# A change to a kernel

A Trainium2 kernel in Tile. Each change is traced through the code before it is run; then its result is given, and at the end why.

## The inputs

From the reference program:

~~~python
D_MODEL = 1024
BATCH = 1
SEQ = 256
DEPTH = 2
HEAD_DIM = 64
A_Q_HEADS = 8
A_KV_HEADS = 2
A_BLOCK = 128
WINDOW = 128
ROPE_THETA = 10000.0
B_HEADS = 8
GRID_W = 64
NA_MAX_KH = 8
NA_KW = 16
NA_QBLOCK_W = 16
NA_SPAN_W = 2 * NA_KW
A_Q_DIM = A_Q_HEADS * HEAD_DIM
A_KV_DIM = A_KV_HEADS * HEAD_DIM
B_DIM = B_HEADS * HEAD_DIM
ATTN_IN = A_Q_DIM + 2 * A_KV_DIM + 3 * B_DIM
ATTN_OUT = A_Q_DIM + B_DIM
SSM_D_INNER = 2 * D_MODEL
SSM_HEAD_DIM = 64
SSM_HEADS = SSM_D_INNER // SSM_HEAD_DIM
SSM_GROUPS = 8
SSM_STATE = 128
SSM_CONV = 5
SSM_CHUNK = 128
SSM_CONV_DIM = SSM_D_INNER + 2 * SSM_GROUPS * SSM_STATE
SSM_IN = SSM_D_INNER + SSM_CONV_DIM + 2 * SSM_HEADS
D_FF = 4 * D_MODEL
DN_ALPHA = (2 * DEPTH) ** 0.25
DN_BETA = (8 * DEPTH) ** -0.25
LN_EPS = 1e-5
RMS_EPS = 1e-5
NEG_INF = -1e30
N_ATTN_LAYERS = (DEPTH + 1) // 2
N_SSM_LAYERS = DEPTH // 2
EPS = 1e-6
BLOCK_Q = 128
RET_HEADS = 4
RET_DK = 64
RET_DV = 128
RET_CHUNK = 128
FOX_HEADS = 4
FOX_DH = 128
MLA_HEADS = 4
def setup_inputs(seed=0):
    out = dict(first_inputs(seed))
    for name, value in second_inputs(seed + 1).items():
        if name != "x":
            out[name + "_2"] = value
    return out
def setup_inputs(seed=0):
    import zlib
    import numpy as np
    out = dict(_drawn_inputs(seed))
    spreads = {}
    factors = {'attn_sink': 8.0,
     'attn_rpb': 5.934,
     'ssm_conv_b': 3.34,
     'ssm_D': 3.925,
     'mla_q_norm_g_2': 8.0,
     'mla_kv_norm_g_2': 5.379,
     'gate_b_2': 8.0,
     'router_grp_b_2': 5.941,
     'router_exp_b_2': 8.0}
    for name, (base, spread) in spreads.items():
        noise = np.random.default_rng([zlib.crc32(name.encode()), seed]).standard_normal(out[name].shape)
        drawn = base * np.exp(spread * noise) if base else spread * noise
        out[name] = __import__('jax').numpy.asarray(drawn.astype(out[name].dtype))
    for name, factor in factors.items():
        out[name] = (out[name] * factor).astype(out[name].dtype)
    return out
~~~

## The kernel

This version passes the check below. Parts that the changes do not touch are left out, as marked.

~~~python
import math
from contextlib import ExitStack, nullcontext
import numpy as np
import concourse.bass as bass
import concourse.tile as tile
from concourse import mybir
F32 = mybir.dt.float32
FR = mybir.dt.float32r
I32 = mybir.dt.int32
AF = mybir.ActivationFunctionType
OP = mybir.AluOpType
PSUM = bass.MemoryType.PSUM
T, D, DEPTH = 256, 1024, 2
AHEAD = 60
ALPHA = (2 * DEPTH) ** 0.25
NEG = -1e30
def f32(a):
    return a.bitcast(F32)
class Job:
    def __init__(self, src, nk, ncol, nsplit):
        self.src, self.nk, self.ncol, self.nsplit = src, nk, ncol, nsplit
        self.raw = None
class Half:
    def __init__(self, job, i):
        self.job, self.i = job, i
        self.hi = self.lo = None
def rows(w, k0, nk, c0, ncol, nsplit=2):
    src = w[k0 * 128:(k0 + nk) * 128, c0:c0 + ncol].rearrange("(k p) n -> p k n", p=128)
    return Job(src, nk, ncol, nsplit)
def cols(w, nk, parts, nsplit=2):
    src = [w[0:nk * 128, c0:c0 + n].rearrange("(k p) n -> p k n", p=128) for c0, n in parts]
    return Job(src, nk, sum(n for _, n in parts), nsplit)
class Stream:
    def __init__(self, K, raw_bufs, split_bufs, lag=0):
        self.K, self.RB, self.RS, self.lag = K, raw_bufs, split_bufs, lag
# ... lines 36 to 42 stand in the diff
            for i in range(j.nsplit):
                self.halves.append(Half(j, i))
    def _dmas(self):
        while self.n_dma < len(self.jobs) and self.live < self.RB:
            j = self.jobs[self.n_dma]
            raw = self.K.ring.tile([128, 2048], F32, name="raw", tag="raw", bufs=self.RB)
            j.raw = raw[:, :j.nk * j.ncol].rearrange("p (k n) -> p k n", k=j.nk)
            if isinstance(j.src, list):
                c = 0
                for a in j.src:
                    n = a.shape[2]
                    self.K.nc.sync.dma_start(j.raw[:, :, c:c + n], a)
                    c += n
            else:
                self.K.nc.sync.dma_start(j.raw, j.src)
            self.live += 1
            self.n_dma += 1
    def _split(self):
        h = self.halves[self.n_split]
        j = h.job
        nc = self.K.nc
        size = j.nk * j.ncol // j.nsplit
        hi = self.K.ring.tile([128, 1024], FR, name="hi", tag="hi", bufs=self.RS)
# ... lines 66 to 72 stand in the diff
            h.hi = hi[:, :size].rearrange("p (k n) -> p k n", k=kk)
            h.lo = lo[:, :size].rearrange("p (k n) -> p k n", k=kk)
        else:
            h.hi, h.lo = hi[:, None, :size], lo[:, None, :size]
        self.n_split += 1
        if h.i == j.nsplit - 1:
            self.live -= 1
    def pump(self, lag=None):
        lag = self.lag if lag is None else lag
        self._dmas()
        while self.n_split < len(self.halves) and self.n_split < self.n_done + self.RS - lag:
            if self.halves[self.n_split].job.raw is None:
                break
            self._split()
            self._dmas()
    def get(self, n):
        while self.n_split < self.n_taken + n:
            self._dmas()
            assert self.n_split < self.n_done + self.RS
            self._split()
        g = self.halves[self.n_taken:self.n_taken + n]
        self.n_taken += n
        self.pump()
        return g
    def done(self, n):
        self.n_done += n
        self.pump()
class Kern:
    def __init__(self, ctx, tc, ins, raw_bufs=4, split_bufs=8):
        self.ctx, self.tc, self.nc, self.I = ctx, tc, tc.nc, ins
        self.ring = ctx.enter_context(tc.tile_pool(name="ring", bufs=1, reuse_waits="tile"))
        self.cst = ctx.enter_context(tc.tile_pool(name="cst", bufs=1, reuse_waits="tile"))
        self.xp = ctx.enter_context(tc.tile_pool(name="xp", bufs=1, reuse_waits="tile"))
        self.rp = ctx.enter_context(tc.tile_pool(name="rows", bufs=1, reuse_waits="tile"))
        self.tp = ctx.enter_context(tc.tile_pool(name="tail", bufs=1, reuse_waits="tile"))
        self.ps = ctx.enter_context(tc.tile_pool(name="ps", bufs=1, space=PSUM))
        self.ready = {}
        self.last = None
        self.ws = Stream(self, raw_bufs, split_bufs)
        self.sides = []
    def side(self, gen, per_tick=1.0):
        self.sides.append([gen, per_tick, 0.0])
    def tick(self):
        for s in list(self.sides):
            s[2] += s[1]
            while s[2] >= 1.0:
                s[2] -= 1.0
                try:
                    next(s[0])
                except StopIteration:
                    self.sides.remove(s)
                    break
    def drain(self):
        while self.sides:
            for s in list(self.sides):
                try:
                    next(s[0])
                except StopIteration:
                    self.sides.remove(s)
    def acc(self):
        return self.ps.tile([128, 512], F32, name="acc", tag="acc", bufs=4)
    def acc2(self):
        return self.pb([128, 512], tag="pb2")
    def pb(self, shape, tag="pb", bufs=2):
        n = int(np.prod(shape[1:]))
        t = self.ps.tile([128, 512], F32, name=tag, tag=tag, bufs=bufs)[:shape[0], :n]
        if len(shape) == 3:
            t = t.rearrange("p (a b) -> p a b", a=shape[1])
        elif len(shape) == 4:
            t = t.rearrange("p (a b c) -> p a b c", a=shape[1], b=shape[2])
        return t
    def mm3(self, P, ah, al, bh, bl, start, stop):
        nc = self.nc
        nc.tensor.matmul(P, ah, bh, start=start, stop=False)
        nc.tensor.matmul(P, ah, bl, start=False, stop=False)
        nc.tensor.matmul(P, al, bh, start=False, stop=stop)
# ... lines 149 to 163 left out
    def dense_a(self, xT, nh, Ps, k0=0, start=True, stop=True, toks=(0, 1), view=None, ticks=True):
        k = k0
        for i in range(nh):
            h, = self.ws.get(1)
            self.a_half(h, xT, k, Ps, toks, start and i == 0, stop and i == nh - 1, view)
            k += h.hi.shape[1]
            self.ws.done(1)
            if ticks:
                self.tick()
    def dense_a_skew(self, xT, nh, Ps, k0, start, after, before=None, hold=False):
        hs = self.ws.get(nh)
        for t in range(2):
            if before is not None:
                before(t)
            for c in range(len(Ps[t])):
                k = k0
                for i, h in enumerate(hs):
# ... lines 181 to 186 left out
        elif r is None:
            self.ws.done(nh)
        else:
            self.last = r
            with self.tc.issue_after(r):
                self.ws.done(nh)
# ... lines 193 to 202 left out
    def b_halves(self, xT, hs, Ps, k):
        for i, h in enumerate(hs):
            self.b_half(h, xT, k, Ps, i == 0, i == len(hs) - 1)
            k += h.hi.shape[1]
    def dense_b(self, xT, nh, Ps, k0=0, ticks=True):
        k = k0
        for i in range(nh):
            h, = self.ws.get(1)
            self.b_half(h, xT, k, Ps, i == 0, i == nh - 1)
            k += h.hi.shape[1]
            self.ws.done(1)
            if ticks:
                self.tick()
    def tsplit(self, src, dst, tok, k0, nk, scale=None):
        nc = self.nc
        dh, dl = dst
        ts = slice(tok * 128, tok * 128 + 128)
        for c in range(0, nk, 4):
# ... lines 221 to 225 left out
            if scale is None:
                nc.scalar.activation(dh[:, o, ts], P, AF.Copy)
                nc.vector.tensor_tensor(dl[:, o, ts], P, f32(dh[:, o, ts]), OP.subtract)
            else:
                nc.scalar.activation(dh[:, o, ts], P, AF.Copy, scale=scale)
                nc.vector.scalar_tensor_tensor(dl[:, o, ts], P, scale, f32(dh[:, o, ts]), op0=OP.mult, op1=OP.subtract)
    def pair(self, pool, nk, name, bufs=None, n=T):
# ... lines 233 to 235 left out
        return self.tc.high_priority(offset=n) if t == 0 else nullcontext()
    def place(self, pool, *tags):
        for name, kb, bufs, dt in tags:
            pool.tile([128, int(kb * 256)], dt, name=name, tag=name, bufs=bufs)
    def load_row(self, pool, src, n, name, tag=None, eng=None):
        t = pool.tile([128, n], F32, name=name, tag=tag or name)
        (eng or self.nc.sync).dma_start(t, bass.AP(tensor=src.tensor, offset=src.offset, ap=[[0, 128], [1, n]]))
        return t
    def row(self, src):
        t = self.rp.tile([128, D], F32, name="row", tag="row", bufs=3)
# ... lines 246 to 255 left out
    def rstd(self, var, eps, name="rstd"):
# ... lines 257 to 260 left out
        self.pow = nc.gpsimd.tensor_tensor(r[:, :n], r[:, :n], self.mhalf[:, :n], OP.pow).ins
        return r
    def layer_norm_tok(self, tok, P, g, b):
        nc = self.nc
        y = self.x[:, tok]
# ... lines 266 to 273 left out
        for c in range(2):
            s = slice(c * 512, c * 512 + 512)
            nc.vector.scalar_tensor_tensor(y[:, s], y[:, s], ag[:, 0:1], g[:, s], op0=OP.subtract, op1=OP.mult)
            i = nc.vector.scalar_tensor_tensor(y[:, s], y[:, s], r[:, 0:1], b[:, s], op0=OP.mult, op1=OP.add)
        return i.ins
# ... lines 279 to 293 left out
    c["slot"] = np.broadcast_to(np.tile(np.arange(1, 65), 2)[None], (128, 128))
# ... lines 295 to 309 left out
def np_dmask():
    lg = np.log1p(-np.exp2(-5.0 - np.arange(4)))
    m, n = np.arange(128)[:, None], np.arange(256)[None, :]
    d = np.where(n >= m, np.exp(lg[:, None, None] * np.maximum(n - m, 0)), 0.0) * 0.125
# ... lines 314 to 339 left out
def rope(K, pool, dst, src, tok, nh, cos, sin, tag="rope"):
# ... lines 341 to 345 left out
    nc.vector.tensor_tensor(dst[:, :, 0:32], a[:, :, 0:32], b[:, :, 32:64], OP.add)
    nc.vector.tensor_tensor(dst[:, :, 32:64], a[:, :, 32:64], b[:, :, 0:32], OP.add)
def softmax_heads(K, pool, heads, scale, o_dst):
    nc = K.nc
    pend = []
    def scores(h):
        qk, bias, sink, v = heads[h]
        S = K.pb([128, 2, 256], tag="pb2", bufs=2)
# ... lines 354 to 371 left out
    def trans(s):
        PT = K.pb([128, 2, 2, 128])
        for kb in range(2):
            for qt in range(2):
                nc.tensor.transpose(PT[:, kb, qt], s[:, qt, kb * 128:kb * 128 + 128], K.ident)
        pT = pool.tile([128, 2, 2, 128], F32, name="smT", tag="smT", bufs=2)
        nc.scalar.activation(pT, PT, AF.Copy)
# ... lines 379 to 399 left out
def attn_layer(K):
    nc, tc, I, ws = K.nc, K.tc, K.I, K.ws
    with ExitStack() as ctx:
# ... lines 403 to 415 left out
        Pq = [[K.acc()], [K.acc()]]
# ... lines 417 to 423 left out
        Ps = [[K.acc()[:, :256]], [K.acc()[:, :256]]]
# ... lines 425 to 433 left out
        def side_a():
# ... lines 435 to 445 left out
            for h in range(8):
                gq, r = divmod(h, 4)
                ps = slice(gq * 64, gq * 64 + 64)
                heads.append(([(qaT[ps, r], kaT[ps])], win.rearrange("p (t k) -> p t k", t=2),
# ... lines 450 to 455 left out
        for dst, sc in ((qbT, 0.125), (kbT, 1.0)):
            P2 = [K.acc().rearrange("p (a b) -> p a b", a=2) for _ in range(2)]
            K.dense_b(xT, 4, [(P2[f // 2][:, f % 2], f * 128, f % 2 == 0) for f in range(4)])
            for f in range(2):
                nc.scalar.activation(dst[:, 2 * f:2 * f + 2], P2[f], AF.Copy, scale=sc)
        Ps = [[K.acc()], [K.acc()]]
# ... lines 462 to 465 left out
        def side_b():
            heads = []
            for h in range(8):
# ... lines 469 to 472 left out
                heads.append(([(qbT[ps, h // 2], kbT[ps, h // 2])], nab[:, h % 2], None, vb[:, :, h * 64:h * 64 + 64]))
# ... lines 474 to 479 left out
        A = [[K.acc(), K.acc()] for t in range(2)]
# ... lines 481 to 486 left out
def mlp_layer(K, l):
    nc, tc, I, ws = K.nc, K.tc, K.I, K.ws
    with ExitStack() as ctx:
# ... lines 490 to 492 left out
        A = [[K.acc(), K.acc()] for t in range(2)]
        hTs = {}
        def hid(f):
            hT = K.tail_pair() if f % 2 else K.pair(p, 4, "hT")
            P2 = [K.pb([128, 2, 256]), K.pb([128, 2, 256], tag="pb2")]
            K.dense_b(xT, 4, [(P2[i // 2][:, i % 2], i * 128, i % 2 == 0) for i in range(4)])
            for c in range(2):
# ... lines 500 to 503 left out
                nc.scalar.activation(hT[0][:, cs], r, AF.Square)
                nc.vector.tensor_tensor(q, r, r, OP.mult)
                nc.vector.tensor_tensor(hT[1][:, cs], q, f32(hT[0][:, cs]), OP.subtract)
            hTs[f] = hT
        hTs[0] = K.pair(p, 4, "hT")
        Ph = [[K.pb([128, 512], tag="pb2")] for _ in range(2)]
# ... lines 510 to 526 left out
        K.ready[0, 0] = [K.row(K.mod[0][1:2]), None]
    K.dense_a_skew(hTs[7], 4, A, 0, False, lambda t: K.layer_norm_tok(t, A[t], g, b))
def ssm_jobs(I):
# ... lines 530 to 532 left out
    for g in range(8):
        j += [rows(w, 0, 8, 2048 + g * 256, 256), cols(w, 8, [(4096 + g * 128, 128), (5120 + g * 128, 128)])]
        if g < 6:
            j.append(z(g + 2))
    return j + [rows(wo, k, 2, 0, 1024) for k in range(0, 16, 2)]
def log1p_exp(K, pool, v, n, name, tag=None):
# ... lines 539 to 554 left out
def ssm_layer(K):
    nc, tc, I, ws = K.nc, K.tc, K.I, K.ws
    with ExitStack() as ctx:
# ... lines 558 to 574 left out
        def z_tiles():
            zss.append(p.tile([128, 2, 256], F32, name="zs", tag="zs", bufs=3))
            return [[K.acc()[:, :256]], [K.acc()[:, :256]]]
        hs = ws.get(4)
        Pz = [z_tiles(), z_tiles()]
        for t in range(2):
            with K.early(t, AHEAD):
                K.tsplit(K.x[:, t], xT, t, 0, 8)
            for i, h in enumerate(hs):
                K.a_half(h, xT, i % 2 * 4, Pz[i // 2], (t,), i % 2 == 0, i % 2 == 1)
                if t == 1:
                    ws.done(1)
# ... lines 587 to 589 left out
        P = K.pb([128, 192])
# ... lines 591 to 596 left out
        P = K.acc()[:, :256]
# ... lines 598 to 600 left out
        P = K.pb([128, 2, 64])
# ... lines 602 to 611 left out
        P = K.pb([128, 3, 2, 32])
# ... lines 613 to 620 left out
        for t in range(2):
            nc.vector.tensor_tensor(wo[:, t], L[:, 2, t], L[:, t, t], OP.subtract)
# ... lines 623 to 629 left out
        nc.vector.tensor_tensor(Ls[:, :, 64:128], Lf, f32(Ls[:, :, 0:64]), OP.subtract)
        P = K.pb([128, 2, 128])
# ... lines 632 to 636 left out
        def conv(dst, P, c, pool_eng):
# ... lines 638 to 644 left out
            acc = p.tile([128, 256], F32, name="ca", tag="ca", bufs=3)
            nc.scalar.activation(acc, P, AF.Identity, scale=w(2), bias=bias)
            for j, d, e in ((0, slice(2, 256), slice(0, 254)), (1, slice(1, 256), slice(0, 255)),
                            (3, slice(0, 255), slice(1, 256)), (4, slice(0, 254), slice(2, 256))):
                if pool_eng:
# ... lines 650 to 652 left out
                    nc.gpsimd.tensor_tensor(acc[:, d], acc[:, d], tmp[:, :n], OP.add)
                else:
                    nc.vector.scalar_tensor_tensor(acc[:, d], u[:, e], w(j), acc[:, d], op0=OP.mult, op1=OP.add)
            th = p.tile([128, 256], F32, name="cth", tag="cth", bufs=2)
            nc.scalar.activation(th, acc, AF.Tanh, scale=0.5)
            nc.vector.scalar_tensor_tensor(dst, th, 1.0, acc, op0=OP.add, op1=OP.mult)
        def core(g, BT, CT, xsT, zs):
# ... lines 660 to 687 left out
            for d in range(2):
                for r in range(0, 4, 2):
                    R = K.pb([128, 2, 256], tag="pb2")
# ... lines 691 to 713 left out
            Y = K.pb([128, 2, 4, 64])
            for t in range(2):
                for h in range(4):
                    for d in range(2):
                        nc.tensor.matmul(Y[:, t, h], E[d][:, h, t], xw[:, d, t, h], start=(d == 0), stop=(d == 1))
            nc.vector.tensor_tensor(y, y, Y, OP.add)
# ... lines 720 to 728 left out
        for g in range(8):
            xsT = p.tile([128, 2, 256], F32, name="xsT", tag="xsT", bufs=2)
            P = K.acc().rearrange("p (a b) -> p a b", a=2)
# ... lines 732 to 736 left out
            P = K.acc().rearrange("p (a b) -> p a b", a=2)
# ... lines 738 to 746 left out
        A = [[K.acc(), K.acc()] for t in range(2)]
# ... lines 748 to 760 left out
def ada(K, p, l):
    nc, I = K.nc, K.I
    last = K.last
    loads, ws = [(j, k) for j in range(6) for k in range(8)], {}
    nxt = [0]
    def load():
        if nxt[0] < len(loads):
            j, k = loads[nxt[0]]
            w = ws[j, k] = p.tile([128, D], F32, name="adaw", tag="adaw", bufs=4)
# ... lines 770 to 773 left out
    for j in range(6):
        acc = p.tile([128, D], F32, name="adac", tag="adac", bufs=2)
        row = p.tile([128, D], F32, name="adar", tag="adar", bufs=1)
# ... lines 777 to 780 left out
        for k in range(8):
            w = ws.pop((j, k))
            with nullcontext() if last is None or j > 1 else K.tc.issue_after(last):
                if k == 0:
                    nc.vector.tensor_scalar(acc, w, K.cact[:, k:k + 1], None, op0=OP.mult)
                else:
                    nc.vector.scalar_tensor_tensor(acc, w, K.cact[:, k:k + 1], acc, op0=OP.mult, op1=OP.add)
            load()
            yield
        for c in range(2):
            P = K.acc2()
            nc.tensor.matmul(P[0:1], K.c["ones"][:, 0:1], acc[:, c * 512:c * 512 + 512], start=True, stop=True)
            nc.vector.tensor_tensor(row[0:1, c * 512:c * 512 + 512], P[0:1], row[0:1, c * 512:c * 512 + 512], OP.add)
        if j in (1, 4):
            nc.vector.scalar_tensor_tensor(row[0:1], row[0:1], 1.0, gain[0:1], op0=OP.add, op1=OP.mult)
        nc.sync.dma_start(K.mod[l][j:j + 1], row[0:1])
        yield
def ada_alone(K):
    with ExitStack() as ctx:
        p = ctx.enter_context(K.tc.tile_pool(name="adap", bufs=1, reuse_waits="tile"))
        for l in range(2):
            for _ in ada(K, p, l):
                pass
def setup2(K, p):
    nc, I = K.nc, K.I
    cr = p.tile([8, 128], F32, name="cr")
    nc.scalar.dma_start(cr, I["c_2"][0].rearrange("(k p) -> k p", p=128))
    pos = p.tile([128, 2], I32, name="pos")
    nc.scalar.dma_start(pos, I["positions_2"][0].rearrange("(t p) -> p t", p=128))
    th = p.tile([8, 128], F32, name="sth")
    nc.scalar.activation(th, cr, AF.Tanh, scale=0.5)
    nc.vector.scalar_tensor_tensor(cr, th, 1.0, cr, op0=OP.add, op1=OP.mult)
    P = K.pb([128, 8])
    nc.tensor.transpose(P, cr, K.ident[0:8, 0:8])
    K.cact = K.cst.tile([128, 8], F32, name="cact")
    nc.scalar.activation(K.cact, P, AF.Copy, scale=0.5)
    pf = p.tile([128, 2], F32, name="pf")
    nc.vector.tensor_copy(pf, pos)
    an = p.tile([128, 2, 32], F32, name="an")
    kk = p.tile([128, 2, 32], F32, name="kk")
    for t in range(2):
        nc.vector.tensor_scalar(an[:, t], K.c["inv"], pf[:, t:t + 1], None, op0=OP.mult)
    big = 12582912.0
    nc.vector.tensor_scalar(kk, an, 1.0 / (2 * math.pi), big, op0=OP.mult, op1=OP.add)
    nc.vector.tensor_scalar(kk, kk, -big, None, op0=OP.add)
    c1 = 6.28125
    c2 = float(np.float32(round((2 * math.pi - c1) * 2 ** 20) / 2 ** 20))
    for cc in (c1, c2, 2 * math.pi - c1 - c2):
        nc.vector.scalar_tensor_tensor(an, kk, -cc, an, op0=OP.mult, op1=OP.add)
    nc.vector.tensor_scalar(an, an, math.pi, -math.pi, op0=OP.min, op1=OP.max)
    nc.vector.scalar_tensor_tensor(kk, an, -1.0, an, op0=OP.mult, op1=OP.max)
    nc.vector.tensor_scalar(kk, kk, -1.0, math.pi / 2, op0=OP.mult, op1=OP.add)
    K.cos2 = K.cst.tile([128, 2, 64], F32, name="cos2")
    K.sin2 = K.cst.tile([128, 2, 64], F32, name="sin2")
    nc.scalar.activation(K.sin2[:, :, 0:32], an, AF.Sin)
    nc.scalar.activation(K.cos2[:, :, 0:32], kk, AF.Sin)
    nc.scalar.activation(K.sin2[:, :, 32:64], K.sin2[:, :, 0:32], AF.Copy, scale=-1.0)
    nc.scalar.activation(K.cos2[:, :, 32:64], K.cos2[:, :, 0:32], AF.Copy)
def mixer_jobs(I, l):
    w, wq, wkv = I["w_in_2"][l], I["mla_wq_up_2"][l], I["mla_wkv_up_2"][l]
    gw, bw, ow = I["gate_w_2"][l], I["branch_w_2"][l], I["out_w_2"][l]
    j = []
    for c, n in ((3072, 452), (1536, 512), (2048, 512), (2560, 512), (0, 512), (512, 512), (1024, 512)):
        j += [rows(w, 0, 4, c, n), rows(w, 4, 4, c, n)]
    j += [rows(wq, 0, 2, 0, 768), rows(wkv, 0, 1, 0, 1024, 1)]
    for i in (1, 0, 2):
        for c in range(2):
            j += [rows(gw, 0, 4, i * D + c * 512, 512), rows(gw, 4, 4, i * D + c * 512, 512),
                  rows(bw[i], 0, 4, c * 512, 512)]
    return j + [rows(ow, k, 2, 0, 1024) for k in range(0, 8, 2)]
def rms_gain(K, tok, dst, sq, g, eps=1e-6):
    nc = K.nc
    ss = K.tp.tile([128, 2], F32, name="rss", tag="rss", bufs=2)
# ... lines 854 to 860 stand in the diff
    for c in range(2):
        s = slice(c * 512, c * 512 + 512)
        if shift is None:
            i = nc.vector.tensor_scalar(dst[:, s], dst[:, s], r[:, 0:1], None, op0=OP.mult)
        else:
            i = nc.vector.scalar_tensor_tensor(dst[:, s], dst[:, s], r[:, 0:1], shift[:, s], op0=OP.mult, op1=OP.add)
    return i.ins
def rms_tok(K, tok, dst, sq, g, shift=None):
    rms_scale(K, dst, rms_gain(K, tok, dst, sq, g), shift)
def causal_heads(K, pool, heads, o_dst):
    nc = K.nc
    def scores(h):
        qk, bias, v = heads[h]
        S = K.pb([128, 384], tag="pb2", bufs=2)
        for i, (qT, kT) in enumerate(qk):
            nc.tensor.matmul(S[:, 0:128], qT[:, 0:128], kT[:, 0:128], start=(i == 0), stop=(i == len(qk) - 1))
        for i, (qT, kT) in enumerate(qk):
            nc.tensor.matmul(S[:, 128:384], qT[:, 128:256], kT, start=(i == 0), stop=(i == len(qk) - 1))
        s = pool.tile([128, 384], F32, name="sm", tag="sm", bufs=2)
        m = pool.tile([128, 8], F32, name="smx", tag="smx", bufs=4)
        parts = (slice(0, 128), slice(128, 384))
        for qt, q in enumerate(parts):
            nc.vector.tensor_tensor_reduce(out=s[:, q], in0=S[:, q], in1=bias[:, q], op0=OP.add, op1=OP.max,
                                           scale=1.0, scalar=-3e38, accum_out=m[:, qt:qt + 1])
        nc.vector.tensor_scalar(m[:, 2:4], m[:, 0:2], -1.0, None, op0=OP.mult)
        for qt, q in enumerate(parts):
            nc.scalar.activation(s[:, q], s[:, q], AF.Exp, bias=m[:, 2 + qt:3 + qt], accum_out=m[:, 4 + qt:5 + qt])
        nc.vector.reciprocal(m[:, 6:8], m[:, 4:6])
        return s, m
    def trans(s):
        PT = K.pb([128, 3, 128])
        for i in range(3):
            nc.tensor.transpose(PT[:, i], s[:, i * 128:i * 128 + 128], K.ident)
        pT = pool.tile([128, 3, 128], F32, name="smT", tag="smT", bufs=1)
        nc.scalar.activation(pT, PT, AF.Copy)
        return pT
    def out(h, pT, m):
        v = heads[h][2]
        O = K.pb([128, 2, 128])
        nc.tensor.matmul(O[:, 0], pT[:, 0], v[:, 0], start=True, stop=True)
        nc.tensor.matmul(O[:, 1], pT[:, 1], v[:, 0], start=True, stop=False)
        nc.tensor.matmul(O[:, 1], pT[:, 2], v[:, 1], start=False, stop=True)
        d = o_dst(h)
        for qt in range(2):
            nc.vector.tensor_scalar(d[:, qt], O[:, qt], m[:, 6 + qt:7 + qt], None, op0=OP.mult)
    n = len(heads)
    st, tr = {}, {}
    for i in range(n + 2):
        if i < n:
            st[i] = scores(i)
        if 0 <= i - 1 < n:
            tr[i - 1] = trans(st[i - 1][0])
        if 0 <= i - 2 < n:
            out(i - 2, tr.pop(i - 2), st.pop(i - 2)[1])
        yield
def retention(K, p, qkT, rv, rg, dm):
    nc = K.nc
    def scores(h):
        ps = slice((h % 2) * 64, (h % 2) * 64 + 64)
        qT, kT = qkT[ps, h // 2], qkT[ps, 2 + h // 2]
        S = K.pb([128, 384], tag="pb2", bufs=2)
# ... lines 922 to 927 left out
    def out(h, s):
# ... lines 929 to 940 left out
        for t in range(2):
            nc.vector.tensor_scalar(ya[:, t], O[:, t], ag[:, t, 0:1], r[:, t:t + 1], op0=OP.subtract, op1=OP.mult)
# ... lines 943 to 950 left out
def mixer_layer(K, l):
    nc, tc, I, ws = K.nc, K.tc, K.I, K.ws
    with ExitStack() as ctx:
        p = ctx.enter_context(tc.tile_pool(name="mix", bufs=1, reuse_waits="tile"))
        gain, shift = K.norm_rows(l, 0)
        if shift is None:
            with tc.high_priority(offset=200):
                shift = p.tile([128, D], F32, name="sh", tag="gt")
                nc.sync.dma_start(shift, bass.AP(tensor=K.mod[l].tensor, offset=K.mod[l].offset, ap=[[0, 128], [1, D]]))
# ... lines 960 to 965 left out
        hT = K.pair(p, 8, "xT")
        def norm(t):
            with K.early(t, AHEAD):
                rms_tok(K, t, hn[:, t], p.tile([128, D], F32, name="rsq", tag="yb"), gain, shift)
                K.tsplit(hn[:, t], hT, t, 0, 8)
        ms = p.tile([128, 2, 452], F32, name="ms", tag="gt")
        Pm = [[K.acc()[:, :452]], [K.acc()[:, :452]]]
        def keep(t):
            nc.scalar.activation(ms[:, t], Pm[t][0], AF.Copy)
        K.dense_a_skew(hT, 4, Pm, 0, True, keep, norm)
# ... lines 976 to 996 left out
        for dst, sc in ((fqT, 128 ** -0.5), (fkT, 1.0)):
            P2 = [K.acc().rearrange("p (a b) -> p a b", a=2) for _ in range(2)]
            K.dense_b(hT, 4, [(P2[f // 2][:, f % 2], f * 128, f % 2 == 0) for f in range(4)])
            for f in range(2):
                nc.scalar.activation(dst[:, 2 * f:2 * f + 2], P2[f], AF.Copy, scale=sc)
        kpeT = p.tile([128, 256], F32, name="kpeT")
        P = K.pb([128, 2, 128])
# ... lines 1004 to 1009 left out
        P = K.pb([128, 2, 4])
# ... lines 1011 to 1014 left out
        nc.scalar.activation(fq, P, AF.Copy, scale=-1.0)
        for h in range(4):
            R = K.pb([128, 256], tag="pb2")
# ... lines 1018 to 1022 left out
        Ps = [[K.acc()], [K.acc()]]
        K.dense_a(hT, 4, Ps)
# ... lines 1025 to 1032 left out
        Ps = [[K.acc()], [K.acc()]]
        K.dense_a(hT, 4, Ps)
        for t in range(2):
# ... lines 1036 to 1040 left out
            PT = K.pb([128, 4, 128])
            for i in range(4):
                nc.tensor.transpose(PT[:, i], rq[:, 2 * i:2 * i + 2].rearrange("p a b -> p (a b)"), K.ident)
            nc.scalar.activation(qkT[:, :, t * 128:t * 128 + 128], PT, AF.Copy)
        for dst in (rv, rg):
            Ps = [[K.acc()], [K.acc()]]
            K.dense_a(hT, 4, Ps)
            for t in range(2):
                P = Ps[t][0]
                if dst is rv:
# ... lines 1051 to 1060 left out
        hs = ws.get(2)
        P2 = [K.acc().rearrange("p (a b) -> p a b", a=2) for _ in range(2)]
        K.b_halves(mv, hs, [(P2[f // 2][:, f % 2], f * 192, f % 2 == 0) for f in range(4)], 0)
        for f in range(2):
            nc.scalar.activation(qnT[:, 2 * f:2 * f + 2], P2[f], AF.Copy, scale=sc)
        for t in range(2):
            P = K.acc().rearrange("p (h d) -> p h d", h=8)[:, 0:4]
            ts = slice(t * 128, t * 128 + 128)
            for k in range(2):
                wh, wl = (x[:, 0].rearrange("p (h d) -> p h d", h=4)[:, :, 128:192] for x in (hs[k].hi, hs[k].lo))
# ... lines 1071 to 1073 left out
            PT = K.pb([128, 2, 128])
            for i in range(2):
                nc.tensor.transpose(PT[:, i], qpe[:, 2 * i:2 * i + 2].rearrange("p a b -> p (a b)"), K.ident)
            nc.scalar.activation(qpeT[:, :, t * 128:t * 128 + 128], PT, AF.Copy, scale=sc)
        ws.done(2)
        hs = ws.get(1)
        P2 = [K.acc().rearrange("p (a b) -> p a b", a=2) for _ in range(2)]
        K.b_halves(mv, hs, [(P2[f // 2][:, f % 2], f * 256, f % 2 == 0) for f in range(4)], 2)
        for f in range(2):
            nc.scalar.activation(knT[:, 2 * f:2 * f + 2], P2[f], AF.Copy)
        for t in range(2):
            P = K.acc()
            ts = slice(t * 128, t * 128 + 128)
            wh, wl = (x[:, 0].rearrange("p (h d) -> p h d", h=4)[:, :, 128:256] for x in (hs[0].hi, hs[0].lo))
            K.mm3(P.rearrange("p (h d) -> p h d", h=4), mv[0][:, 2, ts], mv[1][:, 2, ts], wh, wl, True, True)
            nc.scalar.activation(vc[:, t], P, AF.Copy)
        ws.done(1)
# ... lines 1091 to 1093 left out
        def attn():
            yield from retention(K, p, qkT, rv, rg, dm)
            heads = []
            for h in range(4):
                ps = slice((h % 2) * 64, (h % 2) * 64 + 64)
                heads.append(([(qnT[:, h], knT[:, h]), (qpeT[ps, h // 2], kpeT[ps])], K.c["caus"],
# ... lines 1100 to 1103 left out
        for n, (i, y) in enumerate(((1, yb), (0, rg), (2, yc))):
# ... lines 1105 to 1111 left out
            for c in range(2):
                cs = slice(c * 512, c * 512 + 512)
                Pg = [[K.acc()], [K.acc()]]
                K.dense_a(hT, 4, Pg)
# ... lines 1116 to 1119 left out
                Pb = [[K.acc()], [K.acc()]]
# ... lines 1121 to 1133 left out
        A = [[K.acc(), K.acc()] for t in range(2)]
# ... lines 1135 to 1137 left out
    def after(t):
# ... lines 1139 to 1142 left out
        return i.ins
    K.dense_a_skew(last, 4, A, 0, False, after, hold=True)
# ... lines 1145 to 1154 left out
def route(K, p, lg, ranks):
    nc = K.nc
    X = mybir.AxisListType.X
    small = lambda name, n, dt=F32: p.tile([128, 2, n], dt, name=name)
    g, gm = small("g", 4), p.tile([128, 2], F32, name="gm")
    f = p.tile([128, 2], F32, name="gf")
    nc.vector.tensor_reduce(gm, lg[:, :, 0:4], axis=X, op=OP.max)
    for t in range(2):
        nc.vector.scalar_tensor_tensor(g[:, t], lg[:, t, 0:4], gm[:, t:t + 1], K.c["rank4"], op0=OP.is_equal, op1=OP.mult)
    nc.vector.tensor_reduce(f, g, axis=X, op=OP.max)
    for t in range(2):
        nc.vector.tensor_scalar(g[:, t], K.c["rank4"], f[:, t:t + 1], -1e30, op0=OP.not_equal, op1=OP.mult)
    me = small("me", 32)
    nc.vector.tensor_tensor(me.rearrange("p t (g e) -> p t g e", g=4), lg[:, :, 4:36].rearrange("p t (g e) -> p t g e", g=4),
                            g[:, :, :, None].to_broadcast([128, 2, 4, 8]), OP.add)
    top, key, kt = small("top", 8), small("key", 32), small("kt", 8)
    sel = small("sel", 32, FR)
    for t in range(2):
        nc.vector.max(top[:, t], me[:, t])
    for t in range(2):
        nc.vector.scalar_tensor_tensor(key[:, t], me[:, t], top[:, t, 1:2], K.c["rank32"], op0=OP.is_ge, op1=OP.mult)
    for t in range(2):
        nc.vector.scalar_tensor_tensor(key[:, t], me[:, t], top[:, t, 1:2], key[:, t], op0=OP.is_gt, op1=OP.add)
    for t in range(2):
        nc.vector.max(kt[:, t], key[:, t])
    for t in range(2):
        i = nc.vector.tensor_scalar(sel[:, t], key[:, t], kt[:, t, 1:2], None, op0=OP.is_ge)
    before, ones = ranks[:, 0], ranks[:, 1]
    P = K.pb([128, 3, 32])
    nc.tensor.matmul(P[:, 0], before, sel[:, 0], start=True, stop=True)
    nc.tensor.matmul(P[:, 1], before, sel[:, 1], start=True, stop=False)
    nc.tensor.matmul(P[:, 1], ones, sel[:, 0], start=False, stop=True)
    nc.tensor.matmul(P[:, 2], ones, sel[:, 0], start=True, stop=False)
    nc.tensor.matmul(P[:, 2], ones, sel[:, 1], start=False, stop=True)
    SV = small("SV", 32)
    nc.vector.scalar_tensor_tensor(SV, P[:, 0:2], 1.0, f32(sel), op0=OP.add, op1=OP.mult)
    cnt = p.tile([128, 32], F32, name="cnt")
    nc.scalar.activation(cnt, P[:, 2], AF.Copy)
    return i.ins, SV, f32(sel), cnt, gm, top[:, :, 0], me
def weigh(K, p, lg, sel, cnt, gm, m1, me):
    nc = K.nc
    small = lambda name, n: p.tile([128, 2, n], F32, name=name)
    bc = lambda x, n: x[:, :, None].to_broadcast([128, 2, n])
    X = mybir.AxisListType.X
    eg = small("eg", 4)
    gw = p.tile([128, 2], F32, name="gw")
    nc.vector.tensor_tensor(eg, lg[:, :, 0:4], bc(gm, 4), OP.subtract)
    nc.vector.tensor_tensor(me, me, bc(m1, 32), OP.subtract)
    nc.scalar.activation(eg, eg, AF.Exp)
    nc.scalar.activation(me, me, AF.Exp)
    nc.vector.tensor_reduce(gw, eg, axis=X, op=OP.add)
    nc.vector.reciprocal(gw, gw)
    z = p.tile([128, 2], F32, name="rz")
    nc.vector.tensor_reduce(z, me, axis=X, op=OP.add)
    nc.vector.reciprocal(z, z)
    W = small("W", 32)
    nc.vector.tensor_tensor(W, me, bc(z, 32), OP.mult)
    nc.vector.tensor_tensor(W, W, sel, OP.mult)
    nc.vector.tensor_reduce(z, W, axis=X, op=OP.add)
    nc.vector.reciprocal(z, z)
    nc.vector.tensor_tensor(z, z, gw, OP.mult)
    nc.vector.tensor_tensor(W, W, bc(z, 32), OP.mult)
    mx = p.tile([128, 1], F32, name="cmax")
    nc.vector.tensor_reduce(mx, cnt, axis=X, op=OP.max)
    most = p.tile([128, 1], I32, name="most")
    nc.vector.tensor_copy(most, mx)
    return W, most
def moe_layer(K, l):
    nc, tc, I, ws = K.nc, K.tc, K.I, K.ws
    with ExitStack() as ctx:
        p = ctx.enter_context(tc.tile_pool(name="moe", bufs=1, reuse_waits="tile"))
        out = K.tail(F32)
        rw = p.tile([128, 8, 36], F32, name="rw")
        nc.scalar.dma_start(rw[:, :, 0:4], I["router_grp_w_2"][l].rearrange("(k p) n -> p k n", p=128))
        nc.scalar.dma_start(rw[:, :, 4:36], I["router_exp_w_2"][l].rearrange("(k p) n -> p k n", p=128))
        rb = p.tile([128, 36], F32, name="rb")
        for o, n, nme in ((0, 4, "router_grp_b_2"), (4, 32, "router_exp_b_2")):
            src = I[nme][l]
            nc.scalar.dma_start(rb[:, o:o + n], bass.AP(tensor=src.tensor, offset=src.offset, ap=[[0, 128], [1, n]]))
        ranks = p.tile([128, 2, 128], FR, name="ranks")
        nc.vector.tensor_copy(ranks[:, 0], K.c["stri"])
        nc.vector.tensor_copy(ranks[:, 1], K.c["ones"])
        h2h = p.tile([128, 2, D], FR, name="h2h")
        h2l = p.tile([128, 2, D], FR, name="h2l")
        with tc.tile_pool(name="moef", bufs=1, reuse_waits="tile") as q:
            K.place(q, ("XT", 2, 10, FR), ("OHT", 4, 1, F32), ("OH", 2, 1, FR), ("OHw", 0.5, 2, F32), ("s1", 1, 1, F32),
# ... lines 1241 to 1278 stand in the diff
                XT[G] = (OH, {})
                for t in range(2):
                    i = nc.vector.tensor_tensor(OH[:, t], K.c["slot"][:, None, 0:64].to_broadcast([128, 4, 64]),
                                                SV[:, t, 4 * G:4 * G + 4][:, :, None].to_broadcast([128, 4, 64]), OP.is_equal)
                return i.ins
            def oht(G, a):
                if a == 0:
                    OHT[G] = q.tile([128, 4, 256], F32, name="OHT", tag="OHT", bufs=1)
                PT = K.pb([128, 2, 2, 128])
                for b in range(2):
                    e = 4 * G + a + b
                    for t in range(2):
                        w = q.tile([128, 128], F32, name="OHw", tag="OHw", bufs=2)
                        nc.vector.tensor_scalar(w, K.c["slot"], SV[:, t, e:e + 1], W[:, t, e:e + 1],
                                                op0=OP.is_equal, op1=OP.mult)
                        nc.tensor.transpose(PT[:, b, t], w, K.ident)
                nc.scalar.activation(OHT[G][:, a:a + 2], PT.rearrange("p b t l -> p b (t l)"), AF.Copy)
            def gather(G, d0, d1):
                OH, xt = XT[G]
                for d in range(d0, d1):
                    P = K.pb([128, 2, 4, 64])
                    ds = slice(d * 128, d * 128 + 128)
                    for i, h in enumerate((h2h, h2l)):
                        for t in range(2):
                            nc.tensor.matmul(P[:, i].rearrange("p e s -> p (e s)"), h[:, t, ds],
                                             OH[:, t].rearrange("p e s -> p (e s)"), start=(t == 0), stop=(t == 1))
                    xt[d] = q.tile([128, 4, 128], FR, name="XT", tag="XT", bufs=10)
                    dst = xt[d].rearrange("p e (i s) -> p i e s", i=2)
                    for i in range(2):
                        if d % 2 == 0:
                            nc.scalar.activation(dst[:, i], P[:, i], AF.Copy)
                        else:
                            nc.vector.tensor_copy(dst[:, i], P[:, i])
            def up(e):
                G, i = divmod(e, 4)
                P = K.acc()
                k = 0
                for _ in range(4):
                    h, = ws.get(1)
                    for kk in range(2):
                        for j, w in enumerate((h.hi, h.lo)):
                            nc.tensor.matmul(P, XT[G][1][k][:, i], w[:, kk], start=(k == 0 and j == 0),
                                             stop=(k == 7 and j == 1))
                        k += 1
                    done()
                H[e].append(q.tile([128, 512], F32, name="H", tag="H", bufs=3))
                nc.scalar.activation(H[e][-1], P, AF.Copy)
            def act(e):
                PT = K.pb([128, 2, 4, 64])
                for j in range(2):
                    for f in range(4):
                        nc.tensor.matmul(PT[:, j, f], H[e][j][:, f * 128:f * 128 + 128], K.c["dup"], start=True, stop=True)
                del H[e]
                s = q.tile([128, 4, 64], F32, name="s1", tag="s1", bufs=1)
                AH[e] = q.tile([128, 4, 2, 64], FR, name="ah", tag="ah", bufs=1)
                nc.scalar.activation(s, PT[:, 0], AF.Silu)
                nc.vector.tensor_tensor(s, s, PT[:, 1], OP.mult)
                nc.scalar.activation(AH[e][:, :, 0], s, AF.Copy)
                nc.vector.tensor_tensor(AH[e][:, :, 1], s, f32(AH[e][:, :, 0]), OP.subtract)
            def down(e):
                P = [K.pb([128, 512], tag="pb2") for _ in range(2)]
                for f in range(4):
                    h, = ws.get(1)
# ... lines 1342 to 1345 left out
                    done()
                del AH[e]
                Y[e] = q.tile([128, D], F32, name="Y", tag="Y", bufs=5)
                for c in range(2):
                    nc.scalar.activation(Y[e][:, c * 512:c * 512 + 512], P[c], AF.Copy)
            def scatter(G, t, c):
                cs = slice(c * 512, c * 512 + 512)
                P = K.pb([128, 512])
                for i in range(4):
                    nc.tensor.matmul(P, OHT[G][:, i, t * 128:t * 128 + 128], Y[4 * G + i][:, cs], start=(i == 0), stop=(i == 3))
# ... lines 1356 to 1359 left out
            def last(e):
                for t in range(2):
                    for c in range(2):
                        nc.tensor.matmul(Pl[t][c], OHT[7][:, e - 28, t * 128:t * 128 + 128], Y[e][:, c * 512:c * 512 + 512],
                                         start=(e == 28), stop=(e == 31))
            todo = []
            def done():
                ws.done(1)
                if todo:
                    todo.pop(0)()
            later = lambda f, *a: todo.append(lambda: f(*a))
            prep = gather_prep(0)
            gather(0, 0, 8)
            with tc.issue_after(prep):
                W, most = weigh(K, p, lg, *parts)
# ... lines 1375 to 1378 left out
            for e in range(1, 33):
# ... lines 1380 to 1402 left out
                if e == 32:
                    Pl = [[K.acc() for c in range(2)] for t in range(2)]
# ... lines 1405 to 1415 left out
        general(K, q, l, W, SV, most, h2h, h2l, out)
# ... lines 1417 to 1421 left out
def general(K, p, l, W, SV, most, h2h, h2l, out):
    nc, tc, I = K.nc, K.tc, K.I
    n = nc.values_load(most[0:1, 0:1], min_val=0, max_val=T)
    with tc.If(n > CAP):
        with tc.For_i(0, 32, 1) as e:
# ... lines 1427 to 1434 left out
            nc.vector.tensor_copy(sv, SV[:, :, one].rearrange("p t o -> p (t o)"))
            nc.vector.tensor_copy(wv, W[:, :, one].rearrange("p t o -> p (t o)"))
            for base in (CAP, CAP + 128):
# ... lines 1438 to 1442 left out
                PT = K.pb([128, 2, 128])
                for t in range(2):
                    nc.vector.tensor_scalar(oh[:, t], it, sb[:, t:t + 1], None, op0=OP.is_equal)
                    nc.vector.tensor_scalar(ow[:, t], oh[:, t], wv[:, t:t + 1], None, op0=OP.mult)
                    nc.tensor.transpose(PT[:, t], ow[:, t], K.ident)
                nc.scalar.activation(oT, PT, AF.Copy)
                xt = p.tile([128, 8, 128], F32, name="gxt")
                for d in range(0, 8, 4):
                    P = K.pb([128, 4, 128])
                    for i in range(4):
                        ds = slice((d + i) * 128, (d + i) * 128 + 128)
                        for j, (h, t) in enumerate(((h2h, 0), (h2l, 0), (h2h, 1), (h2l, 1))):
                            nc.tensor.matmul(P[:, i], f32(h[:, t, ds]), oh[:, t], start=(j == 0), stop=(j == 3))
                    nc.vector.tensor_copy(xt[:, d:d + 4], P)
                P1, P3 = K.acc(), K.acc()
# ... lines 1458 to 1464 left out
                PT = K.pb([128, 4, 128])
                for f in range(4):
                    nc.tensor.transpose(PT[:, f], a[:, f * 128:f * 128 + 128], K.ident)
                aT = p.tile([128, 4, 128], F32, name="gaT")
                nc.scalar.activation(aT, PT, AF.Copy)
                y = p.tile([128, 2, 512], F32, name="gy")
                w2 = weight("exp_w2_2", 4, 1024)
                for c in range(2):
                    P = K.acc()
# ... lines 1474 to 1476 left out
                for t in range(2):
                    for c in range(2):
                        P = K.acc()
# ... lines 1480 to 1482 left out
def final_norm(K, dst):
    nc = K.nc
    with ExitStack() as ctx:
# ... lines 1486 to 1488 left out
        for t in range(2):
            rms_tok(K, t, o[:, t], p.tile([128, D], F32, name="rsq", tag="rsq", bufs=2), g)
            nc.sync.dma_start(dst[0, t * 128:t * 128 + 128], o[:, t])
_C, _OFF = np_consts()
ALL = ("attn", "mlp0", "ssm", "mlp1", "mix0", "moe0", "mix1", "moe1", "fin")
def program(ctx, tc, ins, out, phases=ALL, opts=None):
    nc = tc.nc
    K = Kern(ctx, tc, ins, **(opts or {}))
    plan = {"attn": lambda: attn_jobs(ins), "mlp0": lambda: mlp_order(ins, 0), "mlp1": lambda: mlp_order(ins, 1), "ssm": lambda: ssm_jobs(ins),
            "mix0": lambda: mixer_jobs(ins, 0), "mix1": lambda: mixer_jobs(ins, 1), "ada": lambda: [],
            "moe0": lambda: moe_jobs(ins, 0), "moe1": lambda: moe_jobs(ins, 1), "fin": lambda: []}
    for ph in phases:
        K.ws.plan(plan[ph]())
    K.x = K.xp.tile([128, 2, D], F32, name="x", tag="x")
    nc1 = _OFF["win"][0]
    call = K.cst.tile([128, nc1], F32, name="call")
    nc.sync.dma_start(call[:, 0:128], ins["consts"][:, 0:128])
    for t in range(2):
        nc.sync.dma_start(K.x[:, t], ins["x"][0, t * 128:t * 128 + 128])
    K.c = {k: call[:, o:o + n] for k, (o, n) in _OFF.items() if o < nc1}
    K.ident = K.c["ident"]
    o = _OFF["tri"][0]
    K.tri1 = call[:, o:o + 256]
    K.dram = ctx.enter_context(tc.tile_pool(name="dram", bufs=1, space=bass.MemoryType.DRAM))
    K.mod = [K.dram.tile([6, D], F32, name=f"mod{l}") for l in range(2)]
    K.with_ada = True
    K.mhalf = K.cst.tile([128, 16], F32, name="mhalf")
    nc.vector.memset(K.mhalf, -0.5)
    K.ws.pump()
    nc.scalar.dma_start(call[:, 128:nc1], ins["consts"][:, 128:nc1])
# ... lines 1519 to 1534 left out
def kernel(**inputs):
# ... lines 1536 to 1542 left out
    ins = {n: nc.dram_tensor(f"in_{n}", a.shape, mybir.dt.from_np(a.dtype), kind="ExternalInput").ap()
           for n, a in arrays.items()}
    out = nc.dram_tensor("out_0", (1, T, D), F32, kind="ExternalOutput").ap()
    with tile.TileContext(nc, schedule_with_timeline_sim=True) as tc:
        with ExitStack() as ctx:
            program(ctx, tc, ins, out)
    r = run_bass_kernel_spmd(nc, [{f"in_{n}": a for n, a in arrays.items()}], core_ids=[0])
    return r.results[0]["out_0"]
~~~

## The check

Each version is built for the chip and then run in the instruction-level simulator with its race detector on. The run must end, and the outputs must be finite and agree with the reference within bounds. A version can fail by a data race, a semaphore race, a deadlock, NaN or inf, wrong values, a read of memory that it has not written, or a refusal by the build. The simulator fills memory that was never written with NaN and refuses most reads of bytes that still belong to an earlier tile. Tile gives a tile its slot at its first write; tiles of one tag take their slots in the order in which the code first writes them, while other ready work may be reordered; a deadlock over slots is found when the kernel is built. The race detector takes semaphore waits and drains, with what follows from them, as order. Queue order serves between TensorE's matmuls and transposes, except in the row-tile case below; on another engine it does not order a compute instruction's write after an earlier compute instruction's read, whatever the distance. It also counts as data races, when nothing orders them, two engines on one PSUM bank and 32-partition quadrant, reads included; two matmuls from different row tiles of one tiling mode into one bank and quadrant; and two Pool instructions in which different Q7 cores both read or both write the same 16 partitions, the cores being counted from each operand's start partition. A wait on an engine's compute instruction covers its earlier compute instructions. Most reads of SBUF or PSUM bytes last written under another tensor's name are refused, padding included.

## Change 1, to the kernel above

~~~diff
--- before.py
+++ after.py
@@ -36,7 +36,7 @@
         self.jobs, self.halves = [], []
         self.n_dma = self.n_split = self.n_taken = self.n_done = 0
         self.live = 0
-        self.on_pool = False
+        self.pools = ()
     def plan(self, jobs):
         for j in jobs:
             self.jobs.append(j)
@@ -66,7 +66,7 @@
         lo = self.K.ring.tile([128, 1024], FR, name="lo", tag="lo", bufs=self.RS)
         flat = j.raw.rearrange("p k n -> p (k n)")[:, h.i * size:(h.i + 1) * size]
         nc.scalar.activation(hi[:, :size], flat, AF.Copy)
-        eng = nc.gpsimd if self.on_pool else nc.vector
+        eng = nc.gpsimd if self.pools and self.pools[self.n_split % 4] else nc.vector
         eng.tensor_tensor(lo[:, :size], flat, f32(hi[:, :size]), OP.subtract)
         if j.nk % j.nsplit == 0:
             kk = j.nk // j.nsplit
@@ -854,7 +854,7 @@
     K.squared = nc.scalar.activation(sq, K.x[:, tok], AF.Square, scale=D ** -0.5, accum_out=ss[:, 0:1]).ins
     for c in range(2):
         s = slice(c * 512, c * 512 + 512)
-        nc.vector.tensor_tensor(dst[:, s], K.x[:, tok, s], g[:, s], OP.mult)
+        K.gained = nc.vector.tensor_tensor(dst[:, s], K.x[:, tok, s], g[:, s], OP.mult).ins
     return K.rstd(ss[:, 0:1], eps)
 def rms_scale(K, dst, r, shift=None):
     nc = K.nc
@@ -1241,38 +1241,42 @@
                     ("ah", 2, 1, FR))
             gain, shift = K.norm_rows(l, 1)
             lg = p.tile([128, 2, 36], F32, name="lg")
+            copied = None
             def logits(src, hT):
+                nonlocal copied
                 for c in range(0, 8, 4):
                     PT = K.pb([128, 4, 128])
                     for i in range(4):
                         nc.tensor.transpose(PT[:, i], src[:, (c + i) * 128:(c + i + 1) * 128], K.ident)
-                    K.copied = nc.scalar.activation(hT[c // 4], PT, AF.Copy).ins
-                P = K.pb([128, 36], tag="pb2")
+                    copied = nc.scalar.activation(hT[c // 4], PT, AF.Copy).ins
+                P = K.acc()[:, 0:36]
                 for k in range(8):
                     nc.tensor.matmul(P, hT[k // 4][:, k % 4], rw[:, k], start=(k == 0), stop=(k == 7))
                 return P
             hs = [q.tile([128, D], F32, name="hn", tag="Y", bufs=5) for t in range(2)]
-            rs, Pr, scaled = [], [], []
+            rs, Pr = [], []
             for t in range(2):
                 with K.early(t, AHEAD):
                     rs.append(rms_gain(K, t, hs[t], q.tile([128, D], F32, name="rsq", tag="Y", bufs=5), gain))
                     Pr.append(logits(hs[t], [q.tile([128, 4, 128], F32, name="hTf", tag="H", bufs=3) for c in range(2)]))
-                    scaled.append(rms_scale(K, hs[t], rs[t], shift))
-                if t == 0:
-                    sT = q.tile([128, 2, 4, 128], F32, name="sT", tag="Y", bufs=5)
-                    nc.vector.tensor_tensor(rb, logits(shift, [sT[:, c] for c in range(2)]), rb, OP.add)
+            sT = q.tile([128, 2, 4, 128], F32, name="sT", tag="Y", bufs=5)
+            with tc.issue_after(K.squared):
+                nc.vector.tensor_tensor(rb, logits(shift, [sT[:, c] for c in range(2)]), rb, OP.add)
+            with tc.issue_after(K.gained):
+                for t in range(2):
+                    rms_scale(K, hs[t], rs[t], shift)
             for t in range(2):
                 nc.vector.scalar_tensor_tensor(lg[:, t], Pr[t], rs[t][:, 0:1], rb, op0=OP.mult, op1=OP.add)
-            with tc.issue_after(K.pow), tc.issue_after(K.copied):
+            chosen, SV, *parts = route(K, p, lg, ranks)
+            with tc.issue_after(K.pow), tc.issue_after(copied):
                 for t in range(2):
-                    nc.scalar.activation(h2h[:, t], hs[t], AF.Copy)
+                    i = nc.scalar.activation(h2h[:, t], hs[t], AF.Copy)
                 nc.gpsimd.tensor_tensor(h2l[:, 0], hs[0], f32(h2h[:, 0]), OP.subtract)
-                ws.on_pool = True
-                ws.done(4)
-                ws.on_pool = False
-            chosen, SV, *parts = route(K, p, lg, ranks)
-            with tc.issue_after(chosen):
-                nc.vector.tensor_tensor(h2l[:, 1], hs[1], f32(h2h[:, 1]), OP.subtract)
+                with tc.issue_after(i.ins), tc.issue_after(chosen):
+                    nc.vector.tensor_tensor(h2l[:, 1], hs[1], f32(h2h[:, 1]), OP.subtract)
+                    ws.pools = (1, 1, 0, 1)
+                    ws.done(4)
+                    ws.pools = ()
             XT, OHT, H, AH, Y = {}, {}, {}, {}, {}
             def gather_prep(G):
                 OH = q.tile([128, 2, 4, 64], FR, name="OH", tag="OH", bufs=1)
~~~

### Trace

1. Hunks in order.
- `Stream`: `on_pool` becomes the tuple `pools`.
- `_split`: the engine of the `lo` subtract is chosen by `self.pools[self.n_split % 4]`. It touches the ring tags `raw`, `hi` and `lo`.
- `rms_gain`: the gain multiply's instruction is kept in `K.gained`.
- `moe_layer`, logits: `copied` becomes a local with `nonlocal`; the result moves from tag `pb2` to `K.acc()[:, 0:36]`. The shift's logits move after both tokens, under `issue_after(K.squared)`. Both `rms_scale` calls follow under `issue_after(K.gained)`.
- `moe_layer`, rest: `route` moves ahead of the `h2h` copies. `h2l[:, 1]` and `ws.done(4)` sit under two further `issue_after` blocks, with `pools = (1, 1, 0, 1)`.

2. Names. `copied = None` is bound in `moe_layer`, and `logits` is nested in it, so `nonlocal copied` resolves. The three calls of `logits` bind it before `issue_after(copied)`. `logits` has its own `i`. The outer `i` is set by the `h2h` loop before `issue_after(i.ins)`, and `.ins` exists on such results, as in `K.squared = nc.scalar.activation(...).ins`. `K.gained` is set in `rms_gain` for t=1, c=1 before use. The printed lines have no remaining reader of `on_pool`. In the parts left out a setter would only make an unused attribute; a reader would fail, but none is shown.

3. Does `acc` have enough banks? It has bufs=4. The preceding mixer tail holds `A`, four tiles, first written earlier in the code. The logits tiles are then numbers 5, 6 and 7: Pr[0], Pr[1] and the shift's. Pr[0] needs the slot of a tile of `A` that `after(t)` has read. The value `K.x[:, 0]` needed by `rms_gain(0)` itself comes from A[0], and nothing in A[1] depends on the logits. The three live tiles leave one slot. The first `up` takes that fourth slot, or one of the three after `rb` and `lg` have read them. No wait points forward.

4. Is the PSUM use legal? Each `acc` tile is [128, 512] fp32, a full 2 KiB bank, and 36 columns fit. Eight matmuls form one group with `start=(k == 0)`, and no other group is open in that bank, so the clearing of written-bits by the first matmul harms nobody. Vector reads `Pr[t]` as the sole PSUM input of `scalar_tensor_tensor`, with `rs` and `rb` in SBUF. The `rb` add has one PSUM and one SBUF input. Both keep within the Trainium skill's PSUM page, which allows a Vector instruction at most one tensor input from PSUM.

5. The `Y` tag, bufs=5. First writes: rsq0 (Square) and hs0, rsq1 and hs1, then sT. That is five tiles in five slots even if none is released. `sT` is 2*4*128 = 1024 floats, 4 KiB, the slot's size. The old order put sT third; the count is unchanged. The expert outputs `Y[e]` come after `h2h` and `h2l` have read `hs`.

6. The `H` tag, bufs=3. t=0 takes two hTf tiles, t=1 takes one free slot and one of t=0's. Pr[0]'s matmuls release k=0..3 and then 4..7; they wait for nothing of t=1. The tag closes without a cycle. The `pb` tag (bufs=2) carries PT in code order t0, t0, t1, t1, shift, shift, then route's P. Each is released by its own Activation copy.

7. Could the edge to `K.squared` close a cycle? It is the Activation instruction of t=1. It holds back only the two Activation copies of the shift's transposes. The Square needs x[:, 1], a rsq slot and a `rss` slot. t=1's PTs precede the shift's in `pb`, and no PT of t=1 needs a slot taken by the shift. The order is acyclic. The Vector add into `rb` carries no edge, since the anchor is on another engine, and waits for its matmuls by data dependence.

8. `rms_scale` rewrites `hs[t]` in place, while the transposes must read the unscaled product. In code order, `logits(hs[t])` precedes both scales, so the write after read on `hs[t]` is tracked by access history, PE reader against Vector writer. Pr is of unscaled `x*g`, and `lg = Pr*rs + rb`, with `rb` holding shift@W + bias. The scaled value `hs*r + shift` feeds only `h2h` and `h2l`. The algebra is as before. `shift` is read by both the transposes and the scales and is not written in between. `rs[0]` lived until `lg` before as well.

9. `route` is now before `h2h`. It reads `lg`, `ranks` and constants, and none of its printed lines reads `h2h`, `h2l` or stream halves. Its tiles in `p` have distinct names, so no shared tag changes order. `chosen` is the `sel` instruction for t=1 on Vector.

10. The inner block. `h2l[:, 1]` (Vector) waits on `chosen` by edge, and on `hs[1]` and `h2h[:, 1]` by data. `h2l[:, 0]` on Pool follows `K.pow`. Neither the h2h copies nor `chosen` depends on the splits, so the edges to `i.ins` and `chosen` point backward.

11. `ws.done(4)` by hand, lag 0: with RS=8, n_done rises by four and up to four halves are split, provided their raw tile exists. For four consecutive n_split values the indices cover 0..3 in some rotation: three subtracts on Pool, one on Vector (index 2). `n_split` is read before its increment, and the `% 4` keeps the index in 0..3. The operands `flat`, `hi` and `lo` are all SBUF, legal on Pool, and all start at partition 0, so the Q7 cores keep to their own partitions.

12. Can mixed engines deadlock on `lo`? Suppose the Vector subtract is second: it waits for `chosen`, and the third `lo` takes its slot after it. Old hi/lo slots are freed by the mixer's out-projection matmuls, and `x`, hence `chosen`, comes after those. The next raw DMA on Sync waits for these splits. The route's inputs load on the Activation queue, or by `norm_rows` earlier in the code. Nothing that `chosen` needs is behind that DMA.

13. Race check for the halves: the `hi` writer is Activation; readers are Pool or Vector, then PE. `raw` readers are Activation and the chosen engine. A different engine per tile only changes which semaphore Tile waits on, as the instructions carry their own accesses. Numerically an fp32 subtract of nearby values gives the same `lo` within the bounds.

14. Weighing: no fault was found. The riskiest new access is the logits result in `acc`, in slots just used by `A`; it is closed by bufs=4 with three live tiles and by `A` being read into `K.x` first. Next is the in-place scale of `hs`, closed by `logits` preceding it in code. What remains is a slot cycle through lines left out. The forecast is a pass.

Verdict before the run: it passes the check (chance of passing: 88 in 100).

### Result

The version passed the check.

## Why change 1 passed

A near version deadlocked:

~~~text
DeadlockException: Deadlock detected!
Tile raw_10389 (needed by I-10390, InstDMACopy from kernel.py::57) is waiting for a slot of tag 'raw' (without tag= or offset=, a tile's tag is its name) of pool 'ring' (bufs=4); all of that tag's slots are held by raw_10010, raw_10050, raw_10130, raw_10164.
Tile pb2_10326 (needed by I-10327, InstMatmult from kernel.py::1254) is waiting for a slot of tag 'pb2' (without tag= or offset=, a tile's tag is its name) of pool 'ps' (bufs=2); all of that tag's slots are held by pb2_10273, pb2_10304.
[cut]
~~~

From that version to this one:

~~~diff
--- before.py
+++ after.py
@@ -1250,5 +1250,5 @@
                         nc.tensor.transpose(PT[:, i], src[:, (c + i) * 128:(c + i + 1) * 128], K.ident)
                     copied = nc.scalar.activation(hT[c // 4], PT, AF.Copy).ins
-                P = K.pb([128, 36], tag="pb2")
+                P = K.acc()[:, 0:36]
                 for k in range(8):
                     nc.tensor.matmul(P, hT[k // 4][:, k % 4], rw[:, k], start=(k == 0), stop=(k == 7))
~~~

The fragile place is the PSUM slot of each logits result. This change moves `logits(shift, ...)` behind both tokens. `Pr[0]` and `Pr[1]` are released only by the `lg[:, t]` instructions, which read `rb`, and `rb` needs the shift's own result tile. So three result tiles are live at once. `P = K.acc()[:, 0:36]` draws them from tag `acc` with `bufs=4`, so the third is granted without waiting for the first two.

The near version kept `P = K.pb([128, 36], tag="pb2")`, and `pb` gives that tag `bufs=2`. Its message shows the cycle: `pb2_10326`, needed by matmul I-10327, waits while `pb2_10273` and `pb2_10304` hold both slots. By code order the two held tiles are likely `Pr[0]` and `Pr[1]`, and the wanted one the shift's. The `raw_10389` line is likely a consequence: a raw tile is freed only after both of its halves are split, the Vector subtract among the later splits (index 2 of `pools`) stands behind `chosen` through `issue_after(chosen)`, and `chosen` needs `lg`.

The kernel before the change also used `pb2`. There the shift's logits came between the tokens, and the add into `rb` released that slot before `Pr[1]` needed one, so two slots sufficed. The deciding rule, slots per tag against tiles live at once, comes from the code and the message.

On a chip. No chip run of this version is shown, and a pass in the simulator leaves that open.

The trace in hindsight. The forecast was right. Step 3 decided it: three live logits tiles in the four `acc` slots. It counted the right resource but never set it against the two `pb2` slots, so the reason for the new tag went unsaid. One sentence of step 6 is false for one tile: route's `P` is not released by its own Activation copy alone, since the Vector instruction that writes `SV` reads `P[:, 0:2]` and the Activation copy into `cnt` reads only `P[:, 2]`; neither read waits on a later tile, so the forecast stands. Step 3's claim that the slots of `A` come free, and step 12's that old hi/lo slots do, rest partly on left-out lines of `dense_a_skew` and `after(t)`. The pass settles both for the build, along with the slot cycle through left-out lines that step 14 left open. No second fault was named.

To carry over. When a producer is moved behind others whose release depends on its result, count the tiles of each PSUM tag live at that point, following every release to what its reader needs, and compare with `bufs`.
